# A change to a kernel

A Trainium2 kernel in Tile for eight cores. Each change is traced through the code before it is run; then its result is given, and at the end why.

## The inputs

From the reference program:

~~~python
D_MODEL = 1024
BATCH = 1
SEQ = 256
DEPTH = 2
CHUNK = 64
N_MIXERS = 2
N_HEADS = 16
HEAD_DIM = D_MODEL // N_HEADS
IDX_HEADS = 8
IDX_DIM = 64
TOPK_MAX = 256
Q_BLOCK = 128
ATTN_SPLITS = (D_MODEL, 2 * D_MODEL, 3 * D_MODEL,
               3 * D_MODEL + IDX_HEADS * IDX_DIM,
               3 * D_MODEL + IDX_HEADS * IDX_DIM + IDX_DIM)
ATTN_PROJ = 3 * D_MODEL + IDX_HEADS * IDX_DIM + IDX_DIM + IDX_HEADS
SSM_WIDTH = D_MODEL
SSM_GROUP = 16
SSM_GROUPS = SSM_WIDTH // SSM_GROUP
SSM_STATE = 64
SSM_GROUP_BLOCK = 16
D_FF = 2816
CONV_WIDTH = 3
EPS = 1e-6
kernel_name = 'hybrid_dsa_s5_convffn_adaln'
_drawn_inputs = setup_float32
def setup_float32(seed: int = 0) -> dict:
    key = jax.random.key(0)
    ks = jax.random.split(key, 24)
    f32 = jnp.float32
    n_attn = (DEPTH + 1) // 2
    n_ssm = DEPTH // 2
    G, P, GS = SSM_GROUPS, SSM_STATE, SSM_GROUP
    def nrm(k, shape, std):
        return std * jax.random.normal(k, shape, f32)
    lam_im_base = math.pi * jnp.arange(P, dtype=f32)
    return {
        'x': nrm(ks[0], (BATCH, SEQ, D_MODEL), 1.0),
        'c': nrm(ks[1], (BATCH, D_MODEL), 1.0),
        'mod_w': nrm(ks[2], (DEPTH, D_MODEL, 6 * D_MODEL), 0.5 * D_MODEL ** -0.5),
        'mod_b': nrm(ks[3], (DEPTH, 6 * D_MODEL), 0.02),
        'norm_mix_g': 1.0 + nrm(ks[4], (DEPTH, D_MODEL), 0.02),
        'norm_ffn_g': 1.0 + nrm(ks[5], (DEPTH, D_MODEL), 0.02),
        'attn_w_in': nrm(ks[6], (n_attn, D_MODEL, ATTN_PROJ), D_MODEL ** -0.5),
        'attn_w_out': nrm(ks[7], (n_attn, D_MODEL, D_MODEL), D_MODEL ** -0.5),
        'ssm_w_in': nrm(ks[8], (n_ssm, D_MODEL, SSM_WIDTH), D_MODEL ** -0.5),
        'ssm_lam_re': -0.5 + nrm(ks[9], (n_ssm, G, P), 0.01),
        'ssm_lam_im': lam_im_base + nrm(ks[10], (n_ssm, G, P), 0.01),
        'ssm_log_dt': jax.random.uniform(ks[11], (n_ssm, G), f32,
                                         minval=math.log(1e-3), maxval=math.log(1e-1)),
        'ssm_b_re': nrm(ks[12], (n_ssm, G, P, GS), (2.0 * GS) ** -0.5),
        'ssm_b_im': nrm(ks[13], (n_ssm, G, P, GS), (2.0 * GS) ** -0.5),
        'ssm_c_re': nrm(ks[14], (n_ssm, G, GS, P), 0.5),
        'ssm_c_im': nrm(ks[15], (n_ssm, G, GS, P), 0.5),
        'ssm_d': nrm(ks[16], (n_ssm, G, GS), 1.0),
        'ssm_w_glu': nrm(ks[17], (n_ssm, SSM_WIDTH, 2 * D_MODEL), SSM_WIDTH ** -0.5),
        'ffn_w_up': nrm(ks[18], (DEPTH, D_MODEL, 2 * D_FF), D_MODEL ** -0.5),
        'ffn_conv_w': nrm(ks[19], (DEPTH, CONV_WIDTH, 2 * D_FF), CONV_WIDTH ** -0.5),
        'ffn_conv_b': nrm(ks[20], (DEPTH, 2 * D_FF), 0.02),
        'ffn_w_down': nrm(ks[21], (DEPTH, D_FF, D_MODEL), D_FF ** -0.5),
        'final_g': 1.0 + nrm(ks[22], (D_MODEL,), 0.02),
    }
def setup_float32(seed=0):
    import zlib
    import numpy as np
    out = dict(_drawn_inputs(seed))
    spreads = {}
    factors = {'norm_mix_g': 2.717,
     'norm_ffn_g': 6.643,
     'ssm_lam_re': 200.0,
     'ffn_conv_b': 7.192,
     'final_g': 24.568,
     'ssm_lam_im': 64.0,
     'ssm_log_dt': 64.0,
     'ssm_b_re': 64.0,
     'ssm_b_im': 64.0,
     'ssm_c_re': 64.0,
     'ssm_c_im': 64.0}
    for name, (base, spread) in spreads.items():
        noise = np.random.default_rng([zlib.crc32(name.encode()), seed]).standard_normal(out[name].shape)
        drawn = base * np.exp(spread * noise) if base else spread * noise
        out[name] = __import__('jax').numpy.asarray(drawn.astype(out[name].dtype))
    for name, factor in factors.items():
        out[name] = (out[name] * factor).astype(out[name].dtype)
    return out
def setup_inputs():
    return {k: jnp.asarray(v).astype(jnp.bfloat16) for k, v in setup_float32(0).items()}
~~~

## The kernel

This version passes the check below. Parts that the changes do not touch are left out, as marked.

~~~python
import numpy as np
import ml_dtypes
from concourse import mybir, bass
BF = mybir.dt.bfloat16
F16 = mybir.dt.float16
F32 = mybir.dt.float32
ACT = mybir.ActivationFunctionType
ALU = mybir.AluOpType
AX = mybir.AxisListType
G8 = [list(range(8))]
ALLAX = ("core_a", "core_b", "hbm")
NEG = -1.0e30
EPS = 1e-6
LCH = 4
NCH = 64
def input_shard_spec():
    return {
        "x": (None, ALLAX, None),
        "c": (None, ALLAX),
        "mod_w": (None, ALLAX, None),
        "ssm_w_in": (None, None, ALLAX),
        "ssm_lam_re": (None, ALLAX, None),
        "ssm_lam_im": (None, ALLAX, None),
        "ssm_log_dt": (None, ALLAX),
        "ssm_b_re": (None, ALLAX, None, None),
        "ssm_b_im": (None, ALLAX, None, None),
        "ssm_c_re": (None, ALLAX, None, None),
        "ssm_c_im": (None, ALLAX, None, None),
        "ssm_d": (None, ALLAX, None),
        "ffn_w_down": (None, ALLAX, None),
    }
def _ap(t, off, dims):
    b = t[:]
    return bass.AP(b.tensor, b.offset + off, [list(b.ap[0])] + [list(d) for d in dims])
def kernel(tc, ins, outs):
    nc = tc.nc
    out = outs[0]
    V, S, T, P = nc.vector, nc.scalar, nc.tensor, nc.gpsimd
    SYNC = mybir.DependencyInfo(mybir.DependencyClass.Sync, mybir.DependencyReason.DATA)
# ... lines 40 to 66 left out
    NF = f32c.shape[1]
# ... lines 68 to 70 left out
    c_dist = nc.inline_tensor(dist, name="c_dist")
    c_diag = nc.inline_tensor(diag, name="c_diag")
    c_adm = nc.inline_tensor(adm, name="c_adm")
    c_f32 = nc.inline_tensor(f32c, name="c_f32")
    c_bf = nc.inline_tensor(bfc, name="c_bf")
    c_i16 = nc.inline_tensor(np.eye(128, dtype=np.float16), name="c_i16")
    from contextlib import ExitStack
    es = ExitStack()
    with es:
# ... lines 80 to 83 left out
        p2 = es.enter_context(tc.psum_pool(name="p2", bufs=2))
        pp = es.enter_context(tc.psum_pool(name="pp", bufs=1))
        wk = es.enter_context(tc.sbuf_pool(name="wk", bufs=2))
        cnt = [0]
        def bank(dt=F32, pool=None):
            cnt[0] += 1
            n = 512 if dt == F32 else 1024
            return (pool or ps).tile([128, n], dt, name=f"bk{cnt[0]}", tag="bank")
        def banks2():
            cnt[0] += 1
            return p2.tile([128, 2, 512], F32, name=f"bb{cnt[0]}", tag="bank2")
        def sb(shape, dt, name, tag=None):
            return wp.tile(shape, dt, name=name, **({"tag": tag} if tag else {}))
        def after(a, b):
            tc.add_manual_dep(a.ins, b.ins.name, SYNC)
        paced = []
        def load(out, in_, pace=True):
            d = nc.sync.dma_start(out=out, in_=in_)
            if pace:
                if len(paced) >= 2:
                    after(d, paced[-2])
                paced.append(d)
            return d
        def exchange(*moves):
            with tc.collective(replica_groups=G8, shared_outs=[m[1] for m in moves], sems=len(moves)) as cc:
                incs = []
                for (kind, o, i, pat), sem in zip(moves, cc.sems):
                    incs.append(cc.remote_dma_broadcast_einops(o, i, remote_sem=sem, **{kind: pat}))
                for (kind, o, i, pat), sem, inc in zip(moves, cc.sems, incs):
                    cc.wait_inc(sem, inc, acquire=[o])
        AG = "R p f -> S p R f"
        A2A = "R P S F -> S P R F"
        jobs = []
        def pump(n):
            while n and jobs:
                try:
                    next(jobs[0])
                    n -= 1
                except StopIteration:
                    jobs.pop(0)
        def drain(j):
            if j in jobs:
                jobs.remove(j)
            for _ in j:
                pass
        wsrc = sb([128, 512], BF, "wsrc")
        V.memset(wsrc[:], 0.0)
        def warm(n):
            b = bank(pool=pp)
            for _ in range(n):
                T.matmul(b[:], wsrc[:, 0:128], wsrc[:], start=True, stop=True)
        cT = sb([128, 1], BF, "cT")
        nc.sync.dma_start(out=cT[:], in_=ins["c"].rearrange("a p -> p a"))
        mw = [sb([128, 8192], BF, f"mw{l}", f"big{l}") for l in range(2)]
        xo = sb([32, 1024], BF, "xo", "t2d")
        nc.scalar.dma_start(out=xo[:], in_=ins["x"][0])
        bfk = sb([128, 256], BF, "bfk")
        nc.scalar.dma_start(out=bfk[:], in_=c_bf[:, :])
        S.preload_act_table_set("natural_log_exp_and_others")
        ce = sb([128, 1], F32, "ce")
        S.activation(ce[:], cT[:], ACT.Exp, scale=-1.0)
        for i in range(2):
            nc.sync.dma_start(out=mw[0][:, 1024 * i:1024 * i + 1024], in_=ins["mod_w"][0][:, 1024 * i:1024 * i + 1024])
        widx = sb([128, 8, 584], BF, "widx", "dgs")
        awin = ins["attn_w_in"][0].rearrange("(k p) c -> p k c", p=128)
        nc.sync.dma_start(out=widx[:, 0:4], in_=awin[:, 0:4, 3072:3656])
        rows = sb([128, 2, 128], BF, "rows")
        nc.sync.dma_start(out=rows[0:96, 0, :], in_=ins["mod_b"].rearrange("l (k p) -> (l k) p", p=128))
        nc.sync.dma_start(out=rows[0:16, 1, :], in_=ins["norm_mix_g"].rearrange("l (k p) -> (l k) p", p=128))
        f32k = sb([128, NF], F32, "f32k")
        nc.scalar.dma_start(out=f32k[:], in_=c_f32[:, :])
        ldt = sb([128, 8], BF, "ldt")
        nc.scalar.dma_start(out=ldt[:], in_=ins["ssm_log_dt"][0].partition_broadcast(128))
        lrow = sb([8, 4, 64], BF, "lrow")
        for i in range(2):
            nc.scalar.dma_start(out=lrow[:, i, :], in_=ins["ssm_lam_re"][0])
            nc.scalar.dma_start(out=lrow[:, 2 + i, :], in_=ins["ssm_lam_im"][0])
        nc.sync.dma_start(out=rows[16:32, 1, :], in_=ins["norm_ffn_g"].rearrange("l (k p) -> (l k) p", p=128))
        nc.sync.dma_start(out=rows[32:40, 1, :], in_=ins["final_g"].rearrange("(k p) -> k p", p=128))
        pid = nc.sync.partition_id()
        wqkv = sb([128, 3, 8, 128], BF, "wqkv", "wdn1")
        idb = bfk[:, 0:128]
        repb = bfk[0:32, 128:256]
        selm = f32k[:, 0:32]
        gmask = f32k[:, 32:40]
        jrow = f32k[:, 40:40 + NCH]
        selT = f32k[0:32, 40 + NCH:168 + NCH]
        hmask = f32k[:, 168 + NCH:184 + NCH].rearrange("p (a h) -> p a h", a=2)
        pmask = f32k[:, 184 + NCH:186 + NCH]
        epst = sb([128, 1], F32, "epst")
        V.memset(epst[:], EPS)
        onesf = sb([128, 128], F32, "onesf")
        V.memset(onesf[:], 1.0 / 1024)
# ... lines 177 to 184 left out
        V.memset(cwT[:].rearrange("p a b -> p (a b)"), 0.0)
        qz = sb([128, 8, 128], F16, "qz")
        V.memset(qz[:].rearrange("p a b -> p (a b)"), 0.0)
        cond = sb([128, 1], F32, "cond")
        V.tensor_scalar(ce[:], ce[:], 1.0, None, op0=ALU.add)
        V.reciprocal(cond[:], ce[:])
        V.tensor_tensor(cond[:], cond[:], cT[:], op=ALU.mult)
        c2 = sb([128, 2], F16, "c2")
        V.tensor_copy(c2[:, 0:1], cond[:])
        V.tensor_tensor(c2[:, 1:2], cond[:], c2[:, 0:1], op=ALU.subtract)
        modT = sb([128, 96], F32, "modT")
        rowsT = sb([128, 136], F32, "rowsT")
        gmix = lambda l: rowsT[:, 96 + 8 * l:104 + 8 * l]
        gffn = lambda l: rowsT[:, 112 + 8 * l:120 + 8 * l]
        gfin = rowsT[:, 128:136]
        mv = lambda l, i: modT[:, 48 * l + 8 * i:48 * l + 8 * i + 8]
        def mod_mm(l, t0, t1, pool=None):
            n = t1 - t0
            pm = bank(pool=pool)
            pv = pm[:, 0:2 * n].rearrange("p (t two) -> p t two", two=2)
            for t in range(n):
                T.matmul(pv[:, t, :], mw[l][:, (t0 + t) * 128:(t0 + t + 1) * 128], c2[:], start=True, stop=True)
            return pv
        def mod_red(sp, pv):
            return V.tensor_reduce(sp[:], pv, axis=AX.X, op=ALU.add)
        def mod_reduce(ev, n, l0):
            red = wk.tile([128, 96], F32, name=f"red{l0}", tag="red")
            V.tensor_reduce(red[:, 0:n], ev[:].rearrange("p r n -> p n r"), axis=AX.X, op=ALU.add)
            V.tensor_tensor(modT[:, l0:l0 + n], red[:, 0:n], rowsT[:, l0:l0 + n], op=ALU.add)
        xT = sb([128, 8, 32], F32, "xT")
        xt_ = bank(BF)
        for k in range(8):
            T.transpose(xt_[:, 32 * k:32 * k + 32], xo[:, k * 128:(k + 1) * 128], idb[0:32, 0:32])
        V.tensor_copy(xT[:].rearrange("p k t -> p (k t)"), xt_[:, 0:256])
        sp0 = sb([128, 16], F32, "sp0")
        g0 = mod_red(sp0, mod_mm(0, 0, 16))
        l_ = nc.sync.dma_start(out=widx[:, 4:8], in_=awin[:, 4:8, 3072:3656])
        after(l_, g0)
        for i in (1, 2):
            load(wqkv[:, i], awin[:, :, bass.ds(pid * 128 + 1024 * i, 128)])
        admt = sb([32, 256], F32, "admt")
        nc.sync.dma_start(out=admt[:], in_=c_adm[bass.ds(pid, 1), :, :].rearrange("a p f -> (a p) f"))
        id16 = sb([128, 128], F16, "id16")
        nc.sync.dma_start(out=id16[:], in_=c_i16[:, :])
        bA = sb([128, 8, 16], BF, "bA")
        bB = sb([128, 8, 16], BF, "bB")
        bre = ins["ssm_b_re"][0].rearrange("g p c -> p g c")
        bim = ins["ssm_b_im"][0].rearrange("g p c -> p g c")
        nc.sync.dma_start(out=bA[0:64], in_=bre)
        nc.sync.dma_start(out=bA[64:128], in_=bim)
        nc.sync.dma_start(out=bB[0:64], in_=bim)
        nc.sync.dma_start(out=bB[64:128], in_=bre)
        ev0 = sb([128, 8, 16], F32, "ev0")
        exchange(("repeat", ev0[:], sp0[:], AG))
        def bct(a, n=8):
            return a.unsqueeze(2).to_broadcast([128, n, 32])
        def bck(a, n=8):
            return a.unsqueeze(1).to_broadcast([128, n, 32])
        def rstd_of(x, tag, precise=False):
            sq = wk.tile([128, 8, 32], F32 if precise else BF, name=f"sq{tag}", tag="xa" if precise else "sq")
            S.activation(sq[:], x[:], ACT.Square)
            b = bank()
            if precise:
                s1 = wk.tile([128, 32], F32, name=f"s1{tag}", tag="ln")
                V.tensor_reduce(s1[:], sq[:].rearrange("p k t -> p t k"), axis=AX.X, op=ALU.add)
                T.matmul(b[:, 0:32], onesf[:], s1[:], start=True, stop=True)
            else:
                for k in range(8):
                    T.matmul(b[:, 0:32], onesb, sq[:, k, :], start=(k == 0), stop=(k == 7))
            ln = wk.tile([128, 32], F32, name=f"ln{tag}", tag="ln")
            S.activation(ln[:], b[:, 0:32], ACT.Ln, bias=epst[:])
            r = wk.tile([128, 32], F32, name=f"rs{tag}", tag="rs")
            S.activation(r[:], ln[:], ACT.Exp, scale=-0.5)
            if precise:
                q = wk.tile([128, 32], F32, name=f"rq{tag}", tag="rq")
                V.tensor_tensor(q[:], r[:], r[:], op=ALU.mult)
                V.scalar_tensor_tensor(q[:], b[:, 0:32], EPS, q[:], op0=ALU.add, op1=ALU.mult)
                V.tensor_scalar(q[:], q[:], -0.5, 1.5, op0=ALU.mult, op1=ALU.add)
                V.tensor_tensor(r[:], r[:], q[:], op=ALU.mult)
            return r
        r0 = rstd_of(xT, "a0", precise=True)
        rt = bank(BF)
        T.transpose(rt[:, 0:96], rows[0:96, 0, :], idb[0:96, 0:96])
        T.transpose(rt[:, 96:112], rows[0:16, 1, :], idb[0:16, 0:16])
        V.tensor_copy(rowsT[:, 0:112], rt[:, 0:112])
        xn = sb([128, 8, 32], F32, "xn")
        V.tensor_tensor(xn[:], xT[:], bck(r0[:]), op=ALU.mult)
        NP_ = LCH + 1
        MAGIC = 12582912.0
        I2PI = float(np.float32(1.0 / (2 * np.pi)))
        TWOPI = 6.2831845
        lam = sb([128, 2, 8], F32, "lam")
        dtt = sb([128, 8], F32, "dtt")
# ... lines 278 to 281 left out
        psi = sb([128, 8], F32, "psi")
        csp = sb([128, 2, 8 * NP_], F32, "csp")
        cang = [sb([128, 8 * NCH], F32, f"cang{a}", f"sd{a}") for a in range(2)]
        ang = [sb([128, 8 * NCH], F32, f"ang{a}", f"w{a + 1}") for a in range(2)]
# ... lines 286 to 292 left out
        BD = sb([128, LCH, 8, 16], BF, "BD")
        def frac(dst, src, n):
            V.tensor_scalar(n, src, MAGIC, MAGIC, op0=ALU.add, op1=ALU.subtract)
            V.tensor_tensor(dst, src, n, op=ALU.subtract)
        def trig():
            lt = bank(BF, pp)
            T.transpose(lt[:, 0:8], lrow[:].rearrange("g a p -> g (a p)")[:, 0:128], idb[0:8, 0:8])
            T.transpose(lt[:, 8:16], lrow[:].rearrange("g a p -> g (a p)")[:, 128:256], idb[0:8, 0:8])
            S.activation(dtt[:], ldt[:], ACT.Exp)
            V.tensor_copy(lam[:].rearrange("p a g -> p (a g)"), lt[:, 0:16])
            yield
# ... lines 304 to 341 left out
        def b16(a):
            return a.unsqueeze(2).to_broadcast([128, 8, 16])
        def pairs(x):
            return x.rearrange("p (q b) c -> p q b c", b=2)
        bb = sb([128, 2, 8, 16], F32, "bb")
        Wf = sb([128, NP_, 8, 16], BF, "Wf")
        def ssm_prep():
# ... lines 349 to 404 left out
            MT = sb([128, LCH, 8, 16], BF, "MT")
# ... lines 406 to 426 left out
            def ozd(a, t):
                return _ap(Oz, (a * 8 * LCH + t) * 32, [[2 * LCH * 32, 4], [LCH * 32 + 16, 2], [1, 16]])
# ... lines 429 to 446 left out
        def lags():
            V.tensor_copy(_ap(bz, 0, [[64, 4], [48, 2], [1, 16]]), pairs(bb[:, 0]))
            yield
            pkk = bank(pool=pp)
            for g in range(8):
                q = 32 * (g // 2)
# ... lines 453 to 456 left out
            for k in range(LCH):
                V.tensor_tensor(BD[:, k], ksb[:, k].unsqueeze(1).to_broadcast([128, 8, 16]), b16(gmask), op=ALU.mult)
                yield
            dd = sb([128, 1], F32, "dd")
# ... lines 461 to 466 left out
            yield
        j_trig = trig()
        jobs.append(j_trig)
        mod_reduce(ev0, 16, 0)
        m0 = sb([128, 8], F32, "m0")
        V.scalar_tensor_tensor(m0[:], mv(0, 1), 1.0, gmix(0), op0=ALU.add, op1=ALU.mult)
        h32 = sb([128, 8, 32], F32, "h32")
        V.tensor_tensor(h32[:], xn[:], bct(m0[:]), op=ALU.mult)
        V.tensor_tensor(h32[:], h32[:], bct(mv(0, 0)), op=ALU.add)
        hown = sb([128, 2, 8, 32], F16, "hown")
        V.tensor_copy(hown[:, 0], h32[:])
        V.tensor_tensor(hown[:, 1], h32[:], hown[:, 0], op=ALU.subtract)
        pump(4)
        kid = sb([128, 8, 2, 64], BF, "kid", "kid")
        S.copy(kid[:], widx[:, :, 512:576].unsqueeze(2).to_broadcast([128, 8, 2, 64]))
        pki = bank()
        pkv = pki[:, 0:64].rearrange("p (two t) -> p two t", two=2)
        pi = bank()
        piv = pi[:, 0:256].rearrange("p (m two t) -> p m two t", m=4, two=2)
        for m in (4, 0, 1, 2, 3):
            for k in range(8):
                T.matmul(pkv if m == 4 else piv[:, m], kid[:, k].rearrange("p a c -> p (a c)") if m == 4 else widx[:, k, 128 * m:128 * m + 128],
                         hown[:, :, k, :], start=(k == 0), stop=(k == 7))
        pw = bank()
        for i in range(2):
            for k in range(8):
                T.matmul(pw[0:32, 16:24], hown[:, i, k, :], widx[:, k, 576:584],
                         start=(i == 0 and k == 0), stop=(i == 1 and k == 7))
        tlo = sb([128, 5, 32], F32, "tlo")
        qik = sb([128, 4, 32], F32, "qik")
        kiv = sb([128, 32], F32, "kiv")
        kall = sb([128, 256], F32, "kall", "t1a")
        hall0 = sb([128, 8, 256], F16, "hall0", "hall0")
        S.copy(tlo[:, 4, :], pkv[:, 1, :])
        kv_ = V.tensor_tensor(kiv[:], pkv[:, 0, :], tlo[:, 4, :], op=ALU.add)
        exchange(("repeat", hall0[:], hown[:, 0].rearrange("p k t -> p (k t)"), AG),
                 ("repeat", kall[:].rearrange("p (r t) -> p r t", r=8), kiv[:], AG))
        S.copy(tlo[:, 0:4, :], piv[:, 0:4, 1, :])
        V.tensor_tensor(qik[:], piv[:, 0:4, 0, :], tlo[:, 0:4, :], op=ALU.add)
        rt2 = bank(BF, pp)
        T.transpose(rt2[:, 0:40], rows[0:40, 1, :], idb[0:40, 0:40])
        wi = sb([32, 8], F32, "wi")
        S.copy(wi[:], pw[0:32, 16:24])
        T.matmul(pw[:, 0:8], selT, wi[:], start=True, stop=True)
        V.tensor_copy(rowsT[:, 112:136], rt2[:, 16:40])
        wtmp = sb([128, 2, 8], F32, "wtmp")
        V.tensor_tensor(wtmp[:], pw[:, 0:8].unsqueeze(1).to_broadcast([128, 2, 8]), hmask, op=ALU.mult)
        wsel = sb([128, 2], F32, "wsel")
        V.tensor_reduce(wsel[:], wtmp[:], axis=AX.X, op=ALU.add)
        selw = sb([128, 2, 32], F32, "selw")
        for a in range(2):
            V.tensor_scalar(selw[:, a, :], selm, wsel[:, a:a + 1], None, op0=ALU.mult)
        l_ = load(wqkv[:, 0], awin[:, :, bass.ds(pid * 128, 128)])
        after(l_, kv_)
        for i in range(4):
            load(mw[0][:, 2048 + 1024 * i:3072 + 1024 * i], ins["mod_w"][0][:, 2048 + 1024 * i:3072 + 1024 * i])
        crow = sb([16, 352], BF, "crow")
        for h in range(2):
            nc.sync.dma_start(out=crow[6 * h:6 * h + 6, :], in_=ins["ffn_conv_w"].rearrange("l j c -> (l j) c")[:, bass.ds(pid * 352 + 2816 * h, 352)])
            nc.sync.dma_start(out=crow[12 + 2 * h:14 + 2 * h, :], in_=ins["ffn_conv_b"][:, bass.ds(pid * 352 + 2816 * h, 352)])
        crw = sb([128, 4, 64], BF, "crw")
        cre = ins["ssm_c_re"][0].rearrange("g c p -> (g c) p")
        cim = ins["ssm_c_im"][0].rearrange("g c p -> (g c) p")
        for i, src in enumerate((cre, cim, cim, cre)):
            nc.sync.dma_start(out=crw[:, i, :], in_=src)
        dcol = sb([128, 1], BF, "dcol")
        nc.sync.dma_start(out=dcol[:], in_=ins["ssm_d"][0].rearrange("g c -> (g c)").unsqueeze(1))
        distt = sb([64, 256], F16, "distt")
        for i in range(2):
            nc.sync.dma_start(out=distt[32 * i:32 * i + 32, :], in_=c_dist[bass.ds(pid * 32, 32), :])
        diagt = sb([64, 4, 128], F16, "diagt")
        nc.sync.dma_start(out=diagt[:], in_=c_diag[:, :, :])
        wout = sb([128, 8, 1024], BF, "wout", "wout")
        wo_ = ins["attn_w_out"][0].rearrange("(k p) c -> p k c", p=128)
        wup = [sb([128, 2, 8, 352], BF, f"wup{l}") for l in range(2)]
        wdn = [sb([128, 3, 1024], BF, f"wdn{l}", f"wdn{l}") for l in range(2)]
        def load_up(l):
            uw = ins["ffn_w_up"][l].rearrange("(k p) c -> p k c", p=128)
            for kh in range(2):
                for h in (1, 0):
                    load(wup[l][:, h, 4 * kh:4 * kh + 4, :], uw[:, 4 * kh:4 * kh + 4, bass.ds(pid * 352 + 2816 * h, 352)])
        def load_dn(l, gate):
            a = load(wdn[l][:, 0:2, :], ins["ffn_w_down"][l, 0:256, :].rearrange("(k p) c -> p k c", p=128))
            if gate is not None:
                after(a, gate)
            load(wdn[l][0:96, 2, :], ins["ffn_w_down"][l, 256:352, :])
        pump(18)
        rl = sb([128, 2, 256], F32, "rl", "t2c")
        warm(6)
        pl_ = banks2()
        pl = [pl_[:, a, :] for a in range(2)]
        for a in range(2):
            T.matmul(pl[a][:, 0:256], qik[64 * a:64 * a + 64], kall[64 * a:64 * a + 64, :], start=True, stop=True)
        S.activation(rl[:, 0, :], pl[0][:, 0:256], ACT.Relu)
        V.tensor_scalar(rl[:, 1, :], pl[1][:, 0:256], 0.0, None, op0=ALU.max)
        psc = bank()
        for a in range(2):
            T.matmul(psc[0:32, 0:256], selw[:, a, :], rl[:, a, :], start=(a == 0), stop=(a == 1))
        work = sb([32, 256], F32, "work")
        V.tensor_tensor(work[:], psc[0:32, 0:256], admt[:], op=ALU.add)
        hv0 = hall0[:].rearrange("p r (k t) -> p r k t", k=8)
        kvs = sb([128, 3, 256], F16, "kvs")
        vT = sb([128, 256], F16, "vT")
        pk = bank()
        for k in range(8):
            T.matmul(pk[:, 0:256], wqkv[:, 1, k, :], hv0[:, :, k, :], start=(k == 0), stop=(k == 7))
        S.copy(kvs[:, 0], pk[:, 0:256])
        pv_ = bank()
        for k in range(8):
            T.matmul(pv_[:, 0:256], wqkv[:, 2, k, :], hv0[:, :, k, :], start=(k == 0), stop=(k == 7))
        S.copy(vT[:], pv_[:, 0:256])
        pq = bank()
        for k in range(8):
            T.matmul(pq[:, 0:256], wqkv[:, 0, k, :], hv0[:, :, k, :], start=(k == 0), stop=(k == 7))
        pvt = bank(F16)
        for kt in range(2):
            T.transpose(pvt[:, 128 * kt:128 * kt + 128], vT[:, 128 * kt:128 * kt + 128], id16[:])
        vg = S.copy(kvs[:, 1], pvt[:, 0:256])
        S.activation(kvs[:, 2], pq[:, 0:256], ACT.Copy, scale=0.125)
        S.preload_act_table_set("silu_and_others")
        S.activation(csp[:], csp[:], ACT.Sin, scale=TWOPI)
        S.preload_act_table_set("natural_log_exp_and_others")
        sp1 = sb([128, 32], F32, "sp1")
        ev1 = sb([128, 8, 32], F32, "ev1")
        pvb = mod_mm(0, 16, 48)
        kall_ = sb([128, 8, 256], F16, "kall_", "kall_")
        vall = sb([128, 8, 256], F16, "vall", "vall")
        qall = sb([128, 8, 32], F16, "qall")
        exchange(("repeat", kall_[:], kvs[:, 0], AG),
                 ("repeat", vall[:], kvs[:, 1], AG),
                 ("rearrange", qall[:], kvs[:, 2].rearrange("p (r t) -> p r t", r=8), A2A),
                 )
        for i in range(4):
            l_ = load(wout[:, 2 * i:2 * i + 2], wo_[:, 2 * i:2 * i + 2])
            if i == 0:
                after(l_, vg)
        load_up(0)
        NT = (128, 128, 96)
        cws = sb([128, 3, 2, 2], F32, "cws")
        def conv_rows():
            ct_ = bank(BF, pp)
            for i, n in enumerate(NT):
                T.transpose(ct_[0:n, 16 * i:16 * i + 16], crow[:, 128 * i:128 * i + n], idb[0:16, 0:16])
            V.tensor_copy(cwT[:, 0:2, :].rearrange("p a b -> p (a b)"), ct_[:, 0:32])
            yield
            V.tensor_copy(cwT[0:96, 2, :], ct_[0:96, 32:48])
            yield
            V.tensor_reduce(cws[:], cwT[:, :, 0:12].rearrange("p i (h l j) -> p i h l j", h=2, l=2), axis=AX.X, op=ALU.add)
            yield
        class Prep:
            def __init__(self, l):
                self.l = l
                self.dgs = sb([128, 3, 2, 3, 128], BF, f"dgs{l}", "dgs")
                self.zs = [[sb([128, 258], BF, f"zs{l}{i}{half}", f"zs{i}{half}") for half in range(2)] for i in range(3)]
                self.bias = sb([128, 3, 2], F32, f"fb{l}")
                self.shb = sb([128, 8], BF, f"shbf{l}")
                self.m = sb([128, 8], F32, f"mscf{l}")
            def taps(self):
                l = self.l
                for i, n in enumerate(NT):
                    for half in (1, 0):
                        for j in range(3):
                            c_ = cwT[0:n, i, 6 * half + 3 * l + j:6 * half + 3 * l + j + 1]
                            S.activation(self.dgs[0:n, i, half, j, 0:n], idb[0:n, 0:n], ACT.Copy, scale=c_)
                            yield
            def shift(self):
                l = self.l
                V.tensor_copy(self.shb[:], mv(l, 3))
                yield
                pbz = bank(pool=pp)
                for i, n in enumerate(NT):
                    for half in range(2):
# ... lines 639 to 641 left out
                for i, n in enumerate(NT):
                    pz2 = pbz[0:n, 2 * i:2 * i + 2]
                    for half in range(2):
                        V.tensor_scalar(self.zs[i][half][0:n, 0:2], pbz[0:n, 2 * i + half:2 * i + half + 1].to_broadcast([n, 2]), -1.0, None, op0=ALU.mult)
                        yield
                    V.tensor_tensor(self.bias[0:n, i, :], pz2, cws[0:n, i, :, l], op=ALU.mult)
                    yield
                for i, n in enumerate(NT):
                    V.tensor_tensor(self.bias[0:n, i, :], self.bias[0:n, i, :], cwT[0:n, i, 12 + l:16:2], op=ALU.add)
                    yield
            def scale(self):
                V.scalar_tensor_tensor(self.m[:], mv(self.l, 4), 1.0, gffn(self.l), op0=ALU.add, op1=ALU.mult)
        prep0 = Prep(0)
        j_taps = prep0.taps()
        j_conv = conv_rows()
        jobs.append(j_conv)
        j_ssm = ssm_prep()
        jobs.append(j_ssm)
        m8 = sb([32, 8], F32, "m8")
        qzv = qz[:].rearrange("p (a b) c -> p a b c", b=2)
        qav = qall[:].rearrange("p (a b) t -> p a b t", b=2)
        pS = [banks2() for _ in range(2)]
        sv = [pS[t // 2][:, t % 2, 0:256] for t in range(4)]
        for r in range(8):
            V.max(out=m8[:], in_=work[:])
            pump(1)
            if r == 0:
                mod_red(sp1, pvb)
                exchange(("repeat", ev1[:], sp1[:], AG))
            V.match_replace(out=work[:], in_to_replace=m8[:], in_values=work[:], imm_value=-3.0e38)
            if r == 6:
                for b in range(2):
                    for a in range(2):
                        c0 = 32 * (2 * b + a)
                        S.copy(qzv[64 * a:64 * a + 64, :, b, c0:c0 + 32], qav[64 * a:64 * a + 64, :, b, :])
                for _ in range(6):
                    next(j_taps)
                for t in range(4):
                    T.matmul(sv[t], diagt[:, t, :], distt[:], start=True, stop=False, skip_group_check=True)
                    for j in range(2):
                        T.matmul(sv[t], qz[:, 2 * t + j, :], kall_[:, 2 * t + j, :], start=False, stop=False, skip_group_check=True)
            else:
                pump(1)
        mb = sb([32, 256], BF, "mb")
        V.tensor_scalar(mb[:], work[:], -2.0e38, NEG, op0=ALU.is_gt, op1=ALU.mult)
        nmx = [sb([128, 1], F32, f"nmx{t}") for t in range(4)]
        sums = [sb([128, 1], F32, f"sums{t}") for t in range(4)]
        rs4 = [sb([128, 1], F32, f"rs4{t}") for t in range(4)]
        pr = [sb([128, 256], F16, f"pr{t}") for t in range(4)]
        dg = [sb([128, 128], F16, f"dg{t}") for t in range(4)]
        pT = [sb([128, 2, 128], F16, f"pT{t}") for t in range(4)]
        osb = [sb([128, 2, 32], F16, f"osb{t}") for t in range(4)]
        for t in range(4):
            T.matmul(sv[t], repb, mb[:], start=False, stop=True, skip_group_check=True)
        po = bank()
        py = bank()
        def top(t):
            V.tensor_reduce(nmx[t][:], sv[t], axis=AX.X, op=ALU.max, negate=True)
            S.activation(pr[t][:], sv[t], ACT.Exp, bias=nmx[t][:], accum_out=sums[t][:])
        def soft(t):
            V.reciprocal(rs4[t][:], sums[t][:])
            V.tensor_scalar(dg[t][:], id16[:], rs4[t][:], None, op0=ALU.mult)
        def flip(t):
            pt = bank()
            for kt in range(2):
                T.matmul(pt[:, 128 * kt:128 * kt + 128], pr[t][:, 128 * kt:128 * kt + 128], dg[t][:], start=True, stop=True)
            (S.copy if t % 2 else V.tensor_copy)(pT[t][:].rearrange("p a c -> p (a c)"), pt[:, 0:256])
        def pvalue(t):
            for h in range(4):
                pr_, a = 2 * t + h // 2, h % 2
                for kt in range(2):
                    T.matmul(po[64 * a:64 * a + 64, 32 * pr_:32 * pr_ + 32],
                             vall[:, pr_, 128 * kt + 64 * a:128 * kt + 64 * a + 64],
                             pT[t][:, kt, 32 * h:32 * h + 32], start=(kt == 0), stop=(kt == 1))
            (V.tensor_copy if t % 2 else S.copy)(osb[t][:].rearrange("p a t -> p (a t)"), po[:, 64 * t:64 * t + 64])
        def proj(t):
            for k in (2 * t, 2 * t + 1):
                for m in range(8):
                    T.matmul(py[:, 32 * m:32 * m + 32], wout[:, k, 128 * m:128 * m + 128], osb[k // 2][:, k % 2, :],
                             start=(k == 0 and m == 0), stop=(k == 7 and m == 7), skip_group_check=True)
        for t in range(7):
# ... lines 723 to 737 left out
        def residual(x, y, gate, tag):
            t = wk.tile([128, 8, 32], F32, name=f"rt{tag}", tag="rest")
            V.tensor_tensor(t[:], y, bct(gate), op=ALU.mult)
            xn = sb([128, 8, 32], F32, f"x{tag}")
            V.tensor_tensor(xn[:], t[:], x[:], op=ALU.add)
            return xn
        x1 = residual(xT, py[:, 0:256].rearrange("p (m t) -> p m t", m=8), mv(0, 2), "r1")
        def norm_exchange(x, m, tag, extra=(), mid=None):
            xm = sb([128, 8, 32], BF, f"xm{tag}", "xm")
            g = V.tensor_tensor(xm[:], x[:], bct(m[:]), op=ALU.mult)
            r = rstd_of(x, tag)
            if mid:
                mid(g)
            hall = sb([128, 8, 256], BF, f"hall{tag}", {"f0": "vall", "s": "hall0", "f1": "kall_"}[tag])
            rall = sb([128, 8, 32], F32, f"rall{tag}", "rall")
            exchange(("repeat", hall[:], xm[:].rearrange("p k t -> p (k t)"), AG), ("repeat", rall[:], r[:], AG), *extra)
            return hall[:].rearrange("p r (k t) -> p r k t", k=8), rall[:].rearrange("p r t -> p (r t)")
        def ffn(x, l, prep, gate2, tag, mid=None, before=None, late=None):
# ... lines 756 to 761 left out
            def up(i, half):
                n = NT[i]
                pz = bank()
                for k in range(8):
                    T.matmul(pz[0:n, 0:256], wup[l][:, half, k, 128 * i:128 * i + n], hv[:, :, k, :], start=(k == 0), stop=(k == 7))
                V.tensor_tensor(prep.zs[i][half][0:n, 2:258], pz[0:n, 0:256], ra[0:n], op=ALU.mult)
                pump(1)
            def conv(i, half):
                n = NT[i]
                pc = bank()
                for j in range(3):
                    T.matmul(pc[0:n, 0:256], prep.dgs[0:n, i, half, j, 0:n], prep.zs[i][half][0:n, j:j + 256], start=(j == 0), stop=(j == 2))
                return pc
            def glu(i, pcs):
                n = NT[i]
                sg = wk.tile([128, 256], F32, name=f"sg{tag}{i}", tag="sg")
                S.activation(sg[0:n], pcs[0][0:n, 0:256], ACT.Silu, bias=prep.bias[0:n, i, 1:2])
                V.scalar_tensor_tensor(acts[0:n, i, :], pcs[1][0:n, 0:256], prep.bias[0:n, i, 0:1], sg[0:n], op0=ALU.add, op1=ALU.mult)
            def down(i):
                n = NT[i]
                for m_ in range(8):
                    T.matmul(pdv(m_), wdn[l][0:n, i, 128 * m_:128 * m_ + 128], acts[0:n, i, :],
                             start=(i == 0 and m_ % 2 == 0), stop=(i == 2), skip_group_check=True)
# ... lines 785 to 807 left out
            return rv
        def gather_sum(rv, x, tag):
            xn = sb([128, 8, 32], F32, f"xr{tag}")
            for h in range(2):
                pa = bank()
                for r in range(8):
                    T.matmul(pa[:, 0:128], idb, rv[h][:, r].rearrange("p m t -> p (m t)"), start=(r == 0), stop=(r == 7))
                V.tensor_tensor(xn[:, 4 * h:4 * h + 4, :], pa[:, 0:128].rearrange("p (m t) -> p m t", m=4), x[:, 4 * h:4 * h + 4, :], op=ALU.add)
            return xn
# ... lines 817 to 821 left out
        def mid0(g):
            load_dn(0, g)
            for i in range(3):
                load(mw[1][:, 2048 * i:2048 * i + 2048], ins["mod_w"][1][:, 2048 * i:2048 * i + 2048])
            load(wssm[:], ins["ssm_w_in"][0].rearrange("(k p) c -> p k c", p=128))
        def before0():
            drain(j_trig)
            for _ in range(12):
                next(j_taps)
            S.activation(css[:, 0, :], cang[0][:], ACT.Sin, scale=TWOPI)
            S.activation(css[:, 1, :], cang[1][:], ACT.Sin, scale=TWOPI)
            S.copy(ssin[0:64], css[0:64, 1, :])
            S.activation(ssin[64:128], css[64:128, 1, :], ACT.Copy, scale=-1.0)
            S.copy(rL[:], mag[:, :, LCH:LCH + 1].to_broadcast([128, 8, NCH]))
            drain(prep0.shift())
            warm(2)
            pump(8)
        def late0():
            mod_red(sp2, mod_mm(1, 0, 48, pp))
            exchange(("repeat", ev2[:], sp2[:], AG))
            for h in range(2):
                wglu.append(sb([128, 8, 1024], BF, f"wglu{h}", f"big{h}"))
                for i in range(4):
                    load(wglu[h][:, 2 * i:2 * i + 2], wgl[:, 2 * i:2 * i + 2, 1024 * h:1024 * h + 1024])
            load_up(1)
            load_dn(1, None)
# ... lines 848 to 880 left out
        def state_in(hf):
            px = banks2()
            for b in range(2):
                for a in range(2):
                    for gg in range(2):
                        g = 4 * hf + 2 * b + gg
                        q = 32 * (g // 2)
                        for s_ in range(LCH):
                            T.matmul(px[:, b, 128 * a + 64 * gg:128 * a + 64 * gg + 64], Mz[q:q + 32, gg, LCH - 1 - s_, 64 * a:64 * a + 128], usb[q:q + 32, s_, :],
                                     start=(s_ == 0), stop=(s_ == LCH - 1))
            return px
        def scan(hf, px):
            cl = slice(256 * hf, 256 * hf + 256)
            xa = wk.tile([128, 256], BF, name=f"xa{hf}", tag="xab")
            xb = wk.tile([128, 256], BF, name=f"xb{hf}", tag="xbb")
            gs = wk.tile([128, 256], BF, name=f"gs{hf}", tag="gs")
            v2 = lambda x: x.rearrange("p (b f) -> p b f", b=2)
            V.tensor_tensor(v2(xa[:]), px[:, :, 0:128], v2(cosT[:, cl]), op=ALU.mult)
            V.tensor_tensor(v2(xb[:]), px[:, :, 128:256], v2(ssin[:, cl]), op=ALU.mult)
            V.tensor_tensor(xa[:], xa[:], xb[:], op=ALU.add)
            V.tensor_tensor_scan(gs[:], rL[:].rearrange("p g j -> p (g j)")[:, cl], xa[:], 0.0, op0=ALU.mult, op1=ALU.add)
            V.tensor_tensor(gcs[:, 0, 4 * hf:4 * hf + 4].rearrange("p g j -> p (g j)"), gs[:], cosT[:, cl], op=ALU.mult)
            V.tensor_tensor(gcs[:, 1, 4 * hf:4 * hf + 4].rearrange("p g j -> p (g j)"), gs[:], sinT[:, cl], op=ALU.mult)
# ... lines 904 to 920 left out
        for hf in range(2):
# ... lines 922 to 927 left out
            tg = wk.tile([128, 4, 32], F32, name=f"tg{hf}", tag="tg")
# ... lines 929 to 934 left out
        def before1():
            drain(prep1.shift())
            warm(2)
# ... lines 938 to 941 left out
        sq = wk.tile([128, 8, 32], BF, name="sqfin", tag="sq")
# ... lines 943 to 960 left out
~~~

## The check

Each version is built for the chip and then run in the instruction-level simulator with its race detector on. The run must end, and the outputs must be finite and agree with the reference within bounds. A version can fail by a data race, a semaphore race, a deadlock, NaN or inf, wrong values, a read of memory that it has not written, or a refusal by the build. The simulator fills memory that was never written with NaN and refuses most reads of bytes that still belong to an earlier tile. Tile gives a tile its slot at its first write; tiles of one tag take their slots in the order in which the code first writes them, while other ready work may be reordered; a deadlock over slots is found when the kernel is built.

## Change 1, to the kernel above

~~~diff
--- before.py
+++ after.py
@@ -15,7 +15,6 @@
 NCH = 64
 def input_shard_spec():
     return {
-        "x": (None, ALLAX, None),
         "c": (None, ALLAX),
         "mod_w": (None, ALLAX, None),
         "ssm_w_in": (None, None, ALLAX),
@@ -136,31 +135,29 @@
         nc.sync.dma_start(out=cT[:], in_=ins["c"].rearrange("a p -> p a"))
         mw = [sb([128, 8192], BF, f"mw{l}", f"big{l}") for l in range(2)]
         xo = sb([32, 1024], BF, "xo", "t2d")
-        nc.scalar.dma_start(out=xo[:], in_=ins["x"][0])
+        S.preload_act_table_set("natural_log_exp_and_others")
+        apid = nc.scalar.partition_id()
+        nc.scalar.dma_start(out=xo[:], in_=ins["x"][0][bass.ds(apid * 32, 32), :])
+        ce = sb([128, 1], F32, "ce")
+        S.activation(ce[:], cT[:], ACT.Exp, scale=-1.0)
         bfk = sb([128, 256], BF, "bfk")
         nc.scalar.dma_start(out=bfk[:], in_=c_bf[:, :])
-        S.preload_act_table_set("natural_log_exp_and_others")
-        ce = sb([128, 1], F32, "ce")
-        S.activation(ce[:], cT[:], ACT.Exp, scale=-1.0)
+        xr = sb([128, 2, 1024], BF, "xr", "wout")
+        nc.scalar.dma_start(out=xr[:], in_=ins["x"][0].rearrange("(a p) f -> p a f", p=128))
+        id16 = sb([128, 128], F16, "id16")
+        nc.scalar.dma_start(out=id16[:], in_=c_i16[:, :])
         for i in range(2):
             nc.sync.dma_start(out=mw[0][:, 1024 * i:1024 * i + 1024], in_=ins["mod_w"][0][:, 1024 * i:1024 * i + 1024])
+        pid = nc.sync.partition_id()
         widx = sb([128, 8, 584], BF, "widx", "dgs")
         awin = ins["attn_w_in"][0].rearrange("(k p) c -> p k c", p=128)
-        nc.sync.dma_start(out=widx[:, 0:4], in_=awin[:, 0:4, 3072:3656])
         rows = sb([128, 2, 128], BF, "rows")
         nc.sync.dma_start(out=rows[0:96, 0, :], in_=ins["mod_b"].rearrange("l (k p) -> (l k) p", p=128))
         nc.sync.dma_start(out=rows[0:16, 1, :], in_=ins["norm_mix_g"].rearrange("l (k p) -> (l k) p", p=128))
+        nc.sync.dma_start(out=widx[:, 0:2], in_=awin[:, 0:2, 3072:3656])
         f32k = sb([128, NF], F32, "f32k")
-        nc.scalar.dma_start(out=f32k[:], in_=c_f32[:, :])
         ldt = sb([128, 8], BF, "ldt")
-        nc.scalar.dma_start(out=ldt[:], in_=ins["ssm_log_dt"][0].partition_broadcast(128))
         lrow = sb([8, 4, 64], BF, "lrow")
-        for i in range(2):
-            nc.scalar.dma_start(out=lrow[:, i, :], in_=ins["ssm_lam_re"][0])
-            nc.scalar.dma_start(out=lrow[:, 2 + i, :], in_=ins["ssm_lam_im"][0])
-        nc.sync.dma_start(out=rows[16:32, 1, :], in_=ins["norm_ffn_g"].rearrange("l (k p) -> (l k) p", p=128))
-        nc.sync.dma_start(out=rows[32:40, 1, :], in_=ins["final_g"].rearrange("(k p) -> k p", p=128))
-        pid = nc.sync.partition_id()
         wqkv = sb([128, 3, 8, 128], BF, "wqkv", "wdn1")
         idb = bfk[:, 0:128]
         repb = bfk[0:32, 128:256]
@@ -217,23 +214,26 @@
             T.transpose(xt_[:, 32 * k:32 * k + 32], xo[:, k * 128:(k + 1) * 128], idb[0:32, 0:32])
         V.tensor_copy(xT[:].rearrange("p k t -> p (k t)"), xt_[:, 0:256])
         sp0 = sb([128, 16], F32, "sp0")
-        g0 = mod_red(sp0, mod_mm(0, 0, 16))
-        l_ = nc.sync.dma_start(out=widx[:, 4:8], in_=awin[:, 4:8, 3072:3656])
-        after(l_, g0)
+        g0 = mod_red(sp0, mod_mm(0, 0, 16, pp))
+        for i in range(3):
+            l_ = nc.sync.dma_start(out=widx[:, 2 + 2 * i:4 + 2 * i], in_=awin[:, 2 + 2 * i:4 + 2 * i, 3072:3656])
+            if i == 0:
+                after(l_, g0)
         for i in (1, 2):
             load(wqkv[:, i], awin[:, :, bass.ds(pid * 128 + 1024 * i, 128)])
+        nc.sync.dma_start(out=f32k[:], in_=c_f32[:, :])
         admt = sb([32, 256], F32, "admt")
         nc.sync.dma_start(out=admt[:], in_=c_adm[bass.ds(pid, 1), :, :].rearrange("a p f -> (a p) f"))
-        id16 = sb([128, 128], F16, "id16")
-        nc.sync.dma_start(out=id16[:], in_=c_i16[:, :])
+        nc.sync.dma_start(out=rows[16:32, 1, :], in_=ins["norm_ffn_g"].rearrange("l (k p) -> (l k) p", p=128))
+        nc.sync.dma_start(out=rows[32:40, 1, :], in_=ins["final_g"].rearrange("(k p) -> k p", p=128))
+        nc.sync.dma_start(out=ldt[:], in_=ins["ssm_log_dt"][0].partition_broadcast(128))
+        for i in range(2):
+            nc.sync.dma_start(out=lrow[:, i, :], in_=ins["ssm_lam_re"][0])
+            nc.sync.dma_start(out=lrow[:, 2 + i, :], in_=ins["ssm_lam_im"][0])
         bA = sb([128, 8, 16], BF, "bA")
         bB = sb([128, 8, 16], BF, "bB")
         bre = ins["ssm_b_re"][0].rearrange("g p c -> p g c")
         bim = ins["ssm_b_im"][0].rearrange("g p c -> p g c")
-        nc.sync.dma_start(out=bA[0:64], in_=bre)
-        nc.sync.dma_start(out=bA[64:128], in_=bim)
-        nc.sync.dma_start(out=bB[0:64], in_=bim)
-        nc.sync.dma_start(out=bB[64:128], in_=bre)
         ev0 = sb([128, 8, 16], F32, "ev0")
         exchange(("repeat", ev0[:], sp0[:], AG))
         def bct(a, n=8):
@@ -263,12 +263,26 @@
                 V.tensor_tensor(r[:], r[:], q[:], op=ALU.mult)
             return r
         r0 = rstd_of(xT, "a0", precise=True)
+        ssq = [sb([128, 1], F32, f"ssq{a}") for a in range(2)]
+        jk = [sb([128, 1024], BF, f"jk{a}", f"rv{a}") for a in range(2)]
+        S.activation(jk[0][:], xr[:, 0], ACT.Square, accum_out=ssq[0][:])
+        xn = sb([128, 8, 32], F32, "xn")
+        V.tensor_tensor(xn[:], xT[:], bck(r0[:]), op=ALU.mult)
+        V.scalar_tensor_tensor(jk[1][:], xr[:, 1], 1.0, xr[:, 1], op0=ALU.mult, op1=ALU.mult, accum_out=ssq[1][:])
         rt = bank(BF)
         T.transpose(rt[:, 0:96], rows[0:96, 0, :], idb[0:96, 0:96])
         T.transpose(rt[:, 96:112], rows[0:16, 1, :], idb[0:16, 0:16])
         V.tensor_copy(rowsT[:, 0:112], rt[:, 0:112])
-        xn = sb([128, 8, 32], F32, "xn")
-        V.tensor_tensor(xn[:], xT[:], bck(r0[:]), op=ALU.mult)
+        xnr = sb([128, 2, 1024], F16, "xnr", "vall")
+        xnp = [p2.tile([128, 2, 1024], F16, name=f"xnp{a}", tag="bank2") for a in range(2)]
+        rsd = [sb([128, 2], F32, f"rsd{a}") for a in range(2)]
+        for a in range(2):
+            S.activation(rsd[a][:, 0:1], ssq[a][:], ACT.Ln, bias=epst[:], scale=1.0 / 1024)
+            S.activation(rsd[a][:, 1:2], rsd[a][:, 0:1], ACT.Exp, scale=-0.5)
+            V.tensor_scalar(xnr[:, a], xr[:, a], rsd[a][:, 1:2], None, op0=ALU.mult)
+        for k in range(8):
+            for a in range(2):
+                T.transpose(xnp[k // 4][:, 0, 256 * (k % 4) + 128 * a:256 * (k % 4) + 128 * a + 128], xnr[:, a, 128 * k:128 * k + 128], id16[:])
         NP_ = LCH + 1
         MAGIC = 12582912.0
         I2PI = float(np.float32(1.0 / (2 * np.pi)))
@@ -476,17 +490,21 @@
         hown = sb([128, 2, 8, 32], F16, "hown")
         V.tensor_copy(hown[:, 0], h32[:])
         V.tensor_tensor(hown[:, 1], h32[:], hown[:, 0], op=ALU.subtract)
-        pump(4)
-        kid = sb([128, 8, 2, 64], BF, "kid", "kid")
-        S.copy(kid[:], widx[:, :, 512:576].unsqueeze(2).to_broadcast([128, 8, 2, 64]))
+        hall0 = sb([128, 8, 256], F16, "hall0", "hall0")
+        def hmod(k):
+            S.activation(hall0[:, k], xnp[k // 4][:, 0, 256 * (k % 4):256 * (k % 4) + 256], ACT.Identity, bias=modT[:, k:k + 1], scale=m0[:, k:k + 1])
+        for k in range(4):
+            hmod(k)
         pki = bank()
         pkv = pki[:, 0:64].rearrange("p (two t) -> p two t", two=2)
         pi = bank()
         piv = pi[:, 0:256].rearrange("p (m two t) -> p m two t", m=4, two=2)
-        for m in (4, 0, 1, 2, 3):
+        for k in range(8):
+            for a in range(2):
+                T.matmul(pkv[64 * a:64 * a + 64], widx[:, k, 512:576], hown[:, :, k, :], start=(k == 0), stop=(k == 7), skip_group_check=True)
+        for m in range(4):
             for k in range(8):
-                T.matmul(pkv if m == 4 else piv[:, m], kid[:, k].rearrange("p a c -> p (a c)") if m == 4 else widx[:, k, 128 * m:128 * m + 128],
-                         hown[:, :, k, :], start=(k == 0), stop=(k == 7))
+                T.matmul(piv[:, m], widx[:, k, 128 * m:128 * m + 128], hown[:, :, k, :], start=(k == 0), stop=(k == 7))
         pw = bank()
         for i in range(2):
             for k in range(8):
@@ -496,11 +514,11 @@
         qik = sb([128, 4, 32], F32, "qik")
         kiv = sb([128, 32], F32, "kiv")
         kall = sb([128, 256], F32, "kall", "t1a")
-        hall0 = sb([128, 8, 256], F16, "hall0", "hall0")
         S.copy(tlo[:, 4, :], pkv[:, 1, :])
         kv_ = V.tensor_tensor(kiv[:], pkv[:, 0, :], tlo[:, 4, :], op=ALU.add)
-        exchange(("repeat", hall0[:], hown[:, 0].rearrange("p k t -> p (k t)"), AG),
-                 ("repeat", kall[:].rearrange("p (r t) -> p r t", r=8), kiv[:], AG))
+        exchange(("repeat", kall[:].rearrange("p (r t) -> p r t", r=8), kiv[:], AG))
+        for k in range(4, 8):
+            hmod(k)
         S.copy(tlo[:, 0:4, :], piv[:, 0:4, 1, :])
         V.tensor_tensor(qik[:], piv[:, 0:4, 0, :], tlo[:, 0:4, :], op=ALU.add)
         rt2 = bank(BF, pp)
@@ -520,6 +538,15 @@
         after(l_, kv_)
         for i in range(4):
             load(mw[0][:, 2048 + 1024 * i:3072 + 1024 * i], ins["mod_w"][0][:, 2048 + 1024 * i:3072 + 1024 * i])
+        distt = sb([64, 256], F16, "distt")
+        for i in range(2):
+            nc.sync.dma_start(out=distt[32 * i:32 * i + 32, :], in_=c_dist[bass.ds(pid * 32, 32), :])
+        diagt = sb([64, 4, 128], F16, "diagt")
+        nc.sync.dma_start(out=diagt[:], in_=c_diag[:, :, :])
+        nc.sync.dma_start(out=bA[0:64], in_=bre)
+        nc.sync.dma_start(out=bA[64:128], in_=bim)
+        nc.sync.dma_start(out=bB[0:64], in_=bim)
+        nc.sync.dma_start(out=bB[64:128], in_=bre)
         crow = sb([16, 352], BF, "crow")
         for h in range(2):
             nc.sync.dma_start(out=crow[6 * h:6 * h + 6, :], in_=ins["ffn_conv_w"].rearrange("l j c -> (l j) c")[:, bass.ds(pid * 352 + 2816 * h, 352)])
@@ -531,11 +558,6 @@
             nc.sync.dma_start(out=crw[:, i, :], in_=src)
         dcol = sb([128, 1], BF, "dcol")
         nc.sync.dma_start(out=dcol[:], in_=ins["ssm_d"][0].rearrange("g c -> (g c)").unsqueeze(1))
-        distt = sb([64, 256], F16, "distt")
-        for i in range(2):
-            nc.sync.dma_start(out=distt[32 * i:32 * i + 32, :], in_=c_dist[bass.ds(pid * 32, 32), :])
-        diagt = sb([64, 4, 128], F16, "diagt")
-        nc.sync.dma_start(out=diagt[:], in_=c_diag[:, :, :])
         wout = sb([128, 8, 1024], BF, "wout", "wout")
         wo_ = ins["attn_w_out"][0].rearrange("(k p) c -> p k c", p=128)
         wup = [sb([128, 2, 8, 352], BF, f"wup{l}") for l in range(2)]
@@ -550,42 +572,37 @@
             if gate is not None:
                 after(a, gate)
             load(wdn[l][0:96, 2, :], ins["ffn_w_down"][l, 256:352, :])
-        pump(18)
+        pump(10)
         rl = sb([128, 2, 256], F32, "rl", "t2c")
-        warm(6)
+        kvs = sb([128, 3, 256], F16, "kvs")
+        vT = sb([128, 256], F16, "vT")
+        pk = bank()
+        for k in range(8):
+            T.matmul(pk[:, 0:256], wqkv[:, 1, k, :], hall0[:, k], start=(k == 0), stop=(k == 7))
+        S.copy(kvs[:, 0], pk[:, 0:256])
         pl_ = banks2()
         pl = [pl_[:, a, :] for a in range(2)]
         for a in range(2):
             T.matmul(pl[a][:, 0:256], qik[64 * a:64 * a + 64], kall[64 * a:64 * a + 64, :], start=True, stop=True)
         S.activation(rl[:, 0, :], pl[0][:, 0:256], ACT.Relu)
         V.tensor_scalar(rl[:, 1, :], pl[1][:, 0:256], 0.0, None, op0=ALU.max)
-        psc = bank()
+        pv_ = bank()
+        for k in range(8):
+            T.matmul(pv_[:, 0:256], wqkv[:, 2, k, :], hall0[:, k], start=(k == 0), stop=(k == 7))
+        S.copy(vT[:], pv_[:, 0:256])
+        psc = bank(pool=pp)
         for a in range(2):
             T.matmul(psc[0:32, 0:256], selw[:, a, :], rl[:, a, :], start=(a == 0), stop=(a == 1))
         work = sb([32, 256], F32, "work")
         V.tensor_tensor(work[:], psc[0:32, 0:256], admt[:], op=ALU.add)
-        hv0 = hall0[:].rearrange("p r (k t) -> p r k t", k=8)
-        kvs = sb([128, 3, 256], F16, "kvs")
-        vT = sb([128, 256], F16, "vT")
-        pk = bank()
-        for k in range(8):
-            T.matmul(pk[:, 0:256], wqkv[:, 1, k, :], hv0[:, :, k, :], start=(k == 0), stop=(k == 7))
-        S.copy(kvs[:, 0], pk[:, 0:256])
-        pv_ = bank()
-        for k in range(8):
-            T.matmul(pv_[:, 0:256], wqkv[:, 2, k, :], hv0[:, :, k, :], start=(k == 0), stop=(k == 7))
-        S.copy(vT[:], pv_[:, 0:256])
         pq = bank()
         for k in range(8):
-            T.matmul(pq[:, 0:256], wqkv[:, 0, k, :], hv0[:, :, k, :], start=(k == 0), stop=(k == 7))
+            T.matmul(pq[:, 0:256], wqkv[:, 0, k, :], hall0[:, k], start=(k == 0), stop=(k == 7))
         pvt = bank(F16)
         for kt in range(2):
             T.transpose(pvt[:, 128 * kt:128 * kt + 128], vT[:, 128 * kt:128 * kt + 128], id16[:])
         vg = S.copy(kvs[:, 1], pvt[:, 0:256])
         S.activation(kvs[:, 2], pq[:, 0:256], ACT.Copy, scale=0.125)
-        S.preload_act_table_set("silu_and_others")
-        S.activation(csp[:], csp[:], ACT.Sin, scale=TWOPI)
-        S.preload_act_table_set("natural_log_exp_and_others")
         sp1 = sb([128, 32], F32, "sp1")
         ev1 = sb([128, 8, 32], F32, "ev1")
         pvb = mod_mm(0, 16, 48)
@@ -664,11 +681,10 @@
         sv = [pS[t // 2][:, t % 2, 0:256] for t in range(4)]
         for r in range(8):
             V.max(out=m8[:], in_=work[:])
-            pump(1)
-            if r == 0:
+            V.match_replace(out=work[:], in_to_replace=m8[:], in_values=work[:], imm_value=-3.0e38)
+            if r == 3:
                 mod_red(sp1, pvb)
                 exchange(("repeat", ev1[:], sp1[:], AG))
-            V.match_replace(out=work[:], in_to_replace=m8[:], in_values=work[:], imm_value=-3.0e38)
             if r == 6:
                 for b in range(2):
                     for a in range(2):
@@ -680,8 +696,10 @@
                     T.matmul(sv[t], diagt[:, t, :], distt[:], start=True, stop=False, skip_group_check=True)
                     for j in range(2):
                         T.matmul(sv[t], qz[:, 2 * t + j, :], kall_[:, 2 * t + j, :], start=False, stop=False, skip_group_check=True)
-            else:
-                pump(1)
+        drain(j_trig)
+        S.preload_act_table_set("silu_and_others")
+        S.activation(csp[:], csp[:], ACT.Sin, scale=TWOPI)
+        S.preload_act_table_set("natural_log_exp_and_others")
         mb = sb([32, 256], BF, "mb")
         V.tensor_scalar(mb[:], work[:], -2.0e38, NEG, op0=ALU.is_gt, op1=ALU.mult)
         nmx = [sb([128, 1], F32, f"nmx{t}") for t in range(4)]
~~~

### Trace

1. The hunks in order, effects only.
 - Spec: `x` loses its shard entry, so each core holds all 256 rows.
 - Prologue: `xo` is read at `apid * 32`; new `xr` (tag "wout", 4 KiB); `id16`, `pid` and the table preload move up; `widx[:, 0:2]` loads first; the loads of `f32k`, `ldt`, `lrow` and `rows[16:40]` leave.
 - Modulation: `mod_mm(0, 0, 16, pp)`; `widx` in pairs 2–7; the departed loads return on the sync queue; the `bA`/`bB` loads leave.
 - Norm: new `ssq`, `jk` (tags "rv0", "rv1"), `xnr` (tag "vall"), `xnp` (two p2 tiles), `rsd`; 16 transposes.
 - Index matmuls: `pump(4)` and `kid` go; `hmod` fills `hall0` locally; `pkv` is built in two halves.
 - Exchange: only `kall`; then `hmod(4..7)`.
 - Loads: `distt`, `diagt`, `bA`, `bB` move.
 - Projections: `pump(18)` becomes `pump(10)`, `warm(6)` goes, `psc` moves to pp, `hall0[:, k]` becomes the operand; the Sin on `csp` leaves.
 - Top-k loop: both `pump(1)` calls go; `sp1` moves to r=3; `drain(j_trig)` and the Sin follow the loop.

2. Does the local slice of x match the old shard? `ins["x"][0][bass.ds(apid * 32, 32), :]` takes rows 0–31 on core 0, 96–127 on core 3, 224–255 on core 7. `c_dist` is sliced with `pid * 32` and `admt` with `pid`, so token blocks follow the same number. The shape [32, 1024] is unchanged.

3. Is `hall0` filled in the order its readers use? Transpose (k=0, a=0) lands in `xnp[0]` columns 0–127; (5, 1) in `xnp[1]` columns 256+128 = 384 to 511; (7, 1) in columns 896–1023. Column 128a+p is token 128a+p. `hmod(5)` reads columns 256–511 and writes `hall0[:, 5]`, 256 tokens. `kall` is ordered 32r+t, the same token order. Scale `m0[:, k:k+1]` and bias `modT[:, k:k+1]` equal the factors applied to `h32`. Each `xnp[..][:, 0, :]` row is 1024 x 2 B = 2048 B, exactly one bank.

4. Could the p2 slots lock? `xnp` takes both slots of bufs=2. The last readers are `hmod(4..7)`, written before `pl_` is first written by its matmuls. Those readers need `m0` and `modT`, which come from `ev0` and need no later p2 tile. The slots free up.

5. Do the `pkv` halves clear each other? At k=0, a=0 the start matmul writes partitions 0–63; a=1 writes 64–127. The Trainium skill's PSUM page makes the cleared region the bank times the written 32-partition quadrants, so quadrants 0–1 and 2–3 are independent. Each half then adds k=1..7. Closed.

6. Who writes the moved loads before their readers? `widx` pairs 0, 2, 4, 6 cover all eight. `rows[16:40, 1]` is loaded before `rt2`. `lrow`, `ldt` and `f32k` are loaded before `jobs.append(j_trig)` and before `selT`/`hmask` are used; lines 177–184 are left out. `bA`/`bB` loads precede `pump(10)`, the first pump left in the text, so no generator step can read them earlier.

7. The accumulators: `ssq[0]` is ACT's sum of squares, which the skill describes. For `scalar_tensor_tensor` with `accum_out` it does not say which reduction applies; squares summed is the evident intent. `Ln` with scale 1/1024 and `epst` is then the mean square plus EPS, and `Exp` by -0.5 the reciprocal root. This rests on unseen builder behaviour and carries no weight in the verdict.

8. Shared tags: `xr` is written before `wout` and last read by `V.tensor_scalar(xnr...)`; `xnr` is last read by the transposes, and `vall` arrives later through an exchange. `jk` needs no reader. Tile's releases order the later owners. The sequence in pp up to `psc` is the modulation tile, `rt2`, `lt`, `psc`; each of these has its reader soon after its writer. Trig lines 304–341 are left out.

9. What else did the pumps drive? Before the change, `pump(4)` and `pump(18)` gave trig 22 steps, and the top-k loop gave two per trip for r=0..5 plus one at r=6, 13 steps, advancing whatever remained of trig and then `j_conv`. Now trig gets 10 steps, and `drain(j_trig)` finishes it before Sin reads `csp`. So `csp` is complete; that part closes.

10. Does `j_conv` have the same protection? It writes the taps: `V.tensor_copy(cwT[:, 0:2, :]..., ct_[:, 0:32])`. The generator is made and appended with `jobs.append(j_conv)` after `pump(10)`, so that pump cannot advance it. Its body runs only on `next`. Between the append and r=6 the printed lines are `ssm_prep()`, `jobs.append(j_ssm)`, tile declarations, and the loop.
 - Trip r=0: `V.max`, `V.match_replace`; no pump.
 - Trip r=3: also `mod_red(sp1, pvb)` and the exchange; no pump.
 - Trip r=6: the `qz` copies, then `for _ in range(6): next(j_taps)`.
 `drain(j_trig)` comes after r=7 and runs only trig. At r=6 `conv_rows` has executed zero steps.

11. What do those six steps read? `taps` begins at i=0, n=128, half 1 then 0, j=0,1,2, all of tile 0. For l=0, half=1, j=0 it takes `cwT[0:128, 0, 6:7]`; the last is `cwT[0:128, 0, 2:3]`. The latest earlier write is `V.memset(cwT[:]..., 0.0)`. The bytes are therefore written, with zeros; a read of unwritten memory is excluded. Tile tracks accesses in program order, so the later copy waits for these reads, and no race arises.

12. What follows? `S.activation(self.dgs[0:n, i, half, j, 0:n], idb..., ACT.Copy, scale=c_)` writes six zero 128x128 blocks. The generator has moved past i=0, so the twelve steps in `before0` cover only i=1 and 2. Layer 0's `conv(0, half)` multiplies `zs` by zero and returns 0, leaving `glu` with bias alone for 128 of the core's 352 channels per half, on every core. `norm_ffn_g` is scaled by 6.643, so the lost terms are large beside the residual x. All values stay finite.

13. Weighing: step 12 is certain on every schedule, because generator order is fixed at trace time. Nothing printed shows an earlier race, lock or refusal; the `accum_out` form in step 7 is the main open point. The forecast is finite but wrong outputs, from tile 0's taps of layer 0 being built from the zeroed `cwT`.

Verdict before the run: it gives wrong values (chance of passing: 4 in 100).

### Result

The version read memory that it had not written, or went out of bounds.

~~~text
concourse.bass_interp.WorkerFailure: Worker process crashed during simulation: 1 (exit code 1), 2 (exit code 1), 3 (exit code 1), 4 (exit code 1), 5 (exit code 1), 6 (exit code 1), 7 (exit code 1), 8 (exit code 1)
Worker 1 raised RuntimeError: Attempt to read data for sbuf tensor cws_553 (id: 104) accessed memory that's uninitialized
(The other workers' errors are in this exception's `raised`, and on stderr.)
~~~

## Trying a fix

Step 10 found the unrun generator, but steps 11 and 12 followed only `cwT`. The message names `cws`, tile 553, which `conv_rows` writes in its third step. The change removed both `pump(1)` calls from the top-k loop, and its `drain(j_trig)` leaves `j_conv` alone. In `before0`, `drain(prep0.shift())` precedes `pump(8)`, and `shift` multiplies `pz2` by `cws[0:n, i, :, l]`, never written by then. Left-out lines 723 to 737 likely supply no sufficient pump. A drain in `before0` alone would clear the message but keep the six zero taps built at r=6. The repair finishes `conv_rows` before the first `next(j_taps)`, which serves `cwT` and `cws` together. `drain(j_trig)` moves in front of it, to keep the original job order and pp bank order.

~~~diff
--- before.py
+++ after.py
@@ -691,4 +691,6 @@
                         c0 = 32 * (2 * b + a)
                         S.copy(qzv[64 * a:64 * a + 64, :, b, c0:c0 + 32], qav[64 * a:64 * a + 64, :, b, :])
+                drain(j_trig)
+                drain(j_conv)
                 for _ in range(6):
                     next(j_taps)
@@ -697,5 +699,4 @@
                     for j in range(2):
                         T.matmul(sv[t], qz[:, 2 * t + j, :], kall_[:, 2 * t + j, :], start=False, stop=False, skip_group_check=True)
-        drain(j_trig)
         S.preload_act_table_set("silu_and_others")
         S.activation(csp[:], csp[:], ACT.Sin, scale=TWOPI)
~~~

All three `conv_rows` steps now precede every tap and `shift`, so `cws` is written and tile 0 gets real taps. `csp` is still complete before its Sin. No tile is added, and `ct_` follows trig in pp as before. The open risk is `ssm_prep`: it starts only at later pumps, and its left-out lines may meet pp tiles or readers there. Wrong values hidden by the crash are a smaller risk. Chance of passing: 80 in 100.

The patched version passed the check.

The run confirms that finishing `conv_rows` before the first `next(j_taps)` removes the read of `cws` and gives correct outputs; it was not run on a chip. The patch cures the fault. It also puts the rest of trig ahead of trip r=7 in program order, where the change had it after the loop. No run tested that move alone, and its pp-order reason, like the doubt about pumps in lines 723 to 737, guesses at left-out lines.

## Why change 1 failed

The rule, which comes from the code, is that a generator's instructions exist only once it is advanced. In the earlier passing kernel the loop made fifteen pump steps, two per trip but one at r=6, between `jobs.append(j_conv)` and `before0()`. A chip would be harmed too (not run): by the code, the bias would use whatever bytes `cws` held, and at least tile 0's taps would be zero.

The trace in hindsight. Step 10 found that `conv_rows` had run zero steps at r=6. Step 11 then went wrong: it looked at one product of that generator, `cwT`, which `V.memset(cwT[:]..., 0.0)` protects, and excluded a read of unwritten memory altogether. The third step's product, `cws = sb([128, 3, 2, 2], F32, "cws")`, has no memset. No step visited its reader in `shift()`, so the claim in step 12 that all values stay finite, and the verdict from step 13, rested on one buffer.

The zero taps of step 12 are a real consequence of the same omission, but the run stops at `cws` first. Step 12 limits them to tile 0 without support: the twelve `next(j_taps)` in `before0()` also stand above `pump(8)`, so by the printed lines tiles 1 and 2 would take zeros too, unless a left-out pump had run the first steps of `conv_rows`. The patched version has none of these zeros, since its drain precedes the first six `next(j_taps)`.

Step 9's 13 pump steps are right up to r=6; r=7 adds two, making 15. The doubt in step 7 about `accum_out` is answered for the simulator by the patched version, which keeps that line and passes; nothing here settles it for the chip.

To carry over. When a change removes pump calls that advance generator jobs, list every buffer that each starved generator writes and check each one's first reader separately; a memset on one buffer says nothing about its neighbour.
